# A change to a kernel

A Trainium2 kernel in raw Bass. Each change is traced through the code before it is run; then its result is given, and at the end why.

## The inputs

From the reference program:

~~~python
D_MODEL = 2048
BATCH = 1
SEQ = 512
DEPTH = 1
GRID_W = 64
CTX_LEN = 256
Q_BLOCK = 128
HEAD_DIM = 128
BRANCH_W = 512
N_BRANCHES = 4
MIX_W = N_BRANCHES * BRANCH_W
A_HEADS = 4
A_KV_HEADS = 2
B_HEADS = 4
NA_KH = 8
NA_KW = 16
C_HEADS = 4
C_KV_HEADS = 2
WINDOW = 128
D_HEADS = 4
MLA_KV_RANK = 512
MLA_NOPE = 128
MLA_ROPE = 64
MLA_V = 128
MLA_QK = MLA_NOPE + MLA_ROPE
ROPE_THETA = 10000.0
EPS = 1e-6
IN_SPLITS = (
    A_HEADS * HEAD_DIM, A_KV_HEADS * HEAD_DIM, A_KV_HEADS * HEAD_DIM, BRANCH_W,
    B_HEADS * HEAD_DIM, B_HEADS * HEAD_DIM, B_HEADS * HEAD_DIM, BRANCH_W,
    C_HEADS * HEAD_DIM, C_KV_HEADS * HEAD_DIM, C_KV_HEADS * HEAD_DIM, BRANCH_W,
    D_HEADS * MLA_QK, MLA_KV_RANK, MLA_ROPE, BRANCH_W,
)
IN_COLS = sum(IN_SPLITS)
DEPTH_2 = 2
POOL_WINDOWS = (2, 4, 8, 16)
POOL_GROUPS = len(POOL_WINDOWS)
POOL_WIDTH = D_MODEL // 2
POOL_GC = POOL_WIDTH // POOL_GROUPS
DSA_HEADS = 16
DSA_HEAD_DIM = 64
DSA_WIDTH = DSA_HEADS * DSA_HEAD_DIM
def setup_inputs(seed=0):
    out = dict(first_inputs(seed))
    for name, value in second_inputs(seed + 1).items():
        if name != "x":
            out[name + "_2"] = value
    return out
def setup_inputs(seed=0):
    import zlib
    import numpy as np
    out = dict(_drawn_inputs(seed))
    spreads = {}
    factors = {'ctx': 4.438,
     'norm_g': 8.0,
     'b_ada': 8.0,
     'a_q_g': 8.0,
     'a_k_g': 8.0,
     'b_q_g': 8.0,
     'b_k_g': 8.0,
     'b_rpb': 8.0,
     'c_q_g': 8.0,
     'c_k_g': 8.0,
     'c_sink': 8.0,
     'd_q_g': 8.0,
     'd_k_g': 8.0,
     'd_kv_g': 8.0,
     'd_w_uk': 7.342,
     'even_norm_2': 4.371,
     'even_pool_scale_2': 8.0,
     'even_q_gain_2': 8.0,
     'even_k_gain_2': 8.0,
     'odd_norm_2': 8.0,
     'odd_q_gain_2': 8.0,
     'odd_k_gain_2': 8.0,
     'odd_sinks_2': 50.979}
    for name, (base, spread) in spreads.items():
        noise = np.random.default_rng([zlib.crc32(name.encode()), seed]).standard_normal(out[name].shape)
        drawn = base * np.exp(spread * noise) if base else spread * noise
        out[name] = jnp.asarray(drawn.astype(out[name].dtype))
    for name, factor in factors.items():
        out[name] = (out[name] * factor).astype(out[name].dtype)
    return out
~~~

## The kernel

This version passes the check below. Parts that the changes do not touch are left out, as marked.

~~~python
from contextlib import ExitStack
import numpy as np
import concourse.bass as bass
from concourse import mybir
F32 = mybir.dt.float32
F32R = mybir.dt.float32r
ALU = mybir.AluOpType
ACT = mybir.ActivationFunctionType
AX = mybir.AxisListType.X
P = 128
D = 2048
KT = D // P
HALF = KT // 2
SEQ, CTX = 512, 256
TOK = SEQ + CTX
QT = SEQ // P
EPS = 1e-6
NEG = -1e30
GRID_W = 64
# ... lines 20 to 30 left out
RPB_H, RPB_W = 15, 31
RPB_FLAT = 4 * RPB_H * RPB_W + 2 * GRID_W
# ... lines 33 to 45 left out
def shape_constants():
# ... lines 47 to 50 left out
    half = np.arange(P) // 64
# ... lines 52 to 56 left out
    row, col = (tok // GRID_W).astype(np.float32), (tok % GRID_W).astype(np.float32)
# ... lines 58 to 84 left out
    cs = np.clip(qc - 8, 0, GRID_W - 16)
# ... lines 86 to 91 left out
class Group:
    def __init__(self, kind, n=SEQ, gain=None, rotate=False, ones="ones", per=HEAD, dst=None, j=0, width=P,
                 layer=0):
        self.kind, self.n, self.gain, self.rotate, self.ones, self.per = kind, n, gain, rotate, ones, per
        self.dst, self.j, self.width, self.layer = dst, j, width, layer
        self.gate_cols, self.gate_after, self.fill, self.weights = (), 0, None, None
# ... lines 98 to 104 stand in the diff
    return [(0, min(n, 512))] + ([(512, n)] if n > 512 else [])
def keys(mixer, qt):
    return TOK if mixer != "c" else CTX + P * (3 if 0 < qt < QT - 1 else 2)
# ... lines 108 to 118 left out
def plan():
    count = dict(g=0, r=0, c=0, norm=0, stage=0, aux=0, rope=0, silu=0, copy=0, fp32=0)
    landed = [0, 0]
    raw_free, acc_free = [], []
    order = []
    def group(kind, w, col, **kw):
        G = Group(kind, **kw)
        G.js = G.j % 2
        G.split = kind not in ("kn", "vn")
        G.src = (w, col) if w else None
# ... lines 129 to 139 left out
        G.c, G.cs = count["c"], count["c"] % 2
        count["c"] += 1
        G.acc_free = acc_free[G.c - 2] if G.c >= 2 else None
        if kind in ("norm", "qn", "kn", "ckv"):
# ... lines 144 to 146 left out
        if kind in ("norm", "qn", "kn", "ckv", "plain"):
# ... lines 148 to 163 left out
        if kind in ("copy", "qr", "kr", "vn", "kn"):
            G.copy = count["copy"]
            count["copy"] += 1
# ... lines 167 to 177 stand in the diff
        G = Group(kind, gain=gain, dst=dst, j=j, layer=layer)
        G.js, G.src, G.phase = j % 2, (w, col), 2
        G.t, G.g, G.r, G.c = len(late), count["g"], count["r"], count["c"]
        G.rs, G.cs = G.r % 2, G.c % 2
        for n in "grc":
            count[n] += 1
        G.raw_free, G.acc_free = raw_free[G.r - 2], acc_free[G.c - 2]
        G.dmas = 3 if kind == "ikw" else 1
        landed[G.rs] += 16 * G.dmas
        G.landed = landed[G.rs]
        raw_free.append(("lo_done", 2 * G.g + 2))
        acc_free.append(("taken", G.t + 1))
        if kind in ("norm", "kvn"):
# ... lines 191 to 194 left out
        if kind in ("norm", "kvn", "silu", "plain", "ikw"):
# ... lines 196 to 198 left out
        G.hooks, G.rounds = hooks, rounds
# ... lines 200 to 204 left out
        groups[0].fill = kw.pop("fill", None)
        order.append(("run", dict(groups=groups, **kw)))
    def stage(name, **kw):
        order.append((name, dict(kw, total=dict(count))))
    def mixer(m, c0, heads_kv, rotate):
        q, k = f"{m}_q", f"{m}_k"
        keys = [group("norm", "w_in", c0 + 512 + P * j, n=TOK, gain=k, rotate=rotate, dst="K", j=j)
# ... lines 212 to 215 left out
        if m == "c":
            gs = keys + values()
            gs += queries()
            gs += [group("silu", "w_in", c0 + 512 + 2 * P * heads_kv + P * j, j=j, dst="GATE")
                   for j in range(4)]
            for s in range(8):
# ... lines 222 to 228 stand in the diff
        if m == "a":
# ... lines 230 to 245 stand in the diff
    gs = [group("qr", "w_in", (q0 + 384 * p + 128, q0 + 384 * p + 320), j=p) for p in range(2)]
    gs2 = [group("qn", "w_in", q0 + 192 * h, gain="d_qn", j=h, dst="Q", rotate=h % 2 == 1) for h in range(4)]
    gs3 = [group("silu", "w_in", lat + 512 + 64 + P * j, j=j, dst="GATE") for j in range(4)]
    kn, vn, both = [], [], []
    for kind in ("kn", "kn", "vn", "kn", "vn", "kn", "vn", "vn", "vn", "vn"):
# ... lines 251 to 254 left out
        else:
            h = len(vn)
            vn.append(group("vn", None if h else "w_uv", 0, j=h))
            vn[h].weights = vn[0]
        both.append((kn if kind == "kn" else vn)[-1])
# ... lines 260 to 266 stand in the diff
    for j in range(8):
        after("iq", "even_w_in", E_IQ + P * j, j)
# ... lines 269 to 293 left out
    for G in late:
# ... lines 295 to 300 left out
DSA_UNITS = [(j, qt) for j in range(8) for qt in range(QT)]
# ... lines 302 to 312 left out
def build(nc, T, out):
    order, tail = plan()
    K1 = 1024
    base = 16512
    top = [0]
    def at(name, cols, off, dt=F32, rows=P):
        top[0] = max(top[0], off + 4 * cols)
        assert off + 4 * cols <= nc.sbuf_usable_end - base, name
        return nc.alloc_sbuf_tensor_at(name, [rows, cols], dt, offset=base + off)
# ... lines 322 to 339 left out
    SWAP_A, SWAP_D = const("swap_a_sb", P), const("swap_d_sb", P)
# ... lines 341 to 343 left out
    FOLD = const("fold_sb", 2)
# ... lines 345 to 351 left out
    Q, K = at("q_t", 4 * SEQ, 136 * K1), at("k_t", 4 * TOK, 144 * K1)
    V, VA = at("v_nat", 6 * 512, 156 * K1), at("v_nat_ac", 6 * 256, 150 * K1)
    GADA = [at(f"gate_ring{s}", KT * P, (156 + 8 * s) * K1) for s in range(2)]
    QR = at("q_rope", 2 * SEQ, 168 * K1)
    GATE = at("gate_t", 4 * SEQ, 172 * K1)
    PB = [at(f"p{s}", TOK, (180 + 3 * s) * K1) for s in range(2)]
    PTS = [at(f"p_t{s}", TOK, (186 + 3 * s) * K1) for s in range(2)]
    ON = [at(f"o_nat{s}", P, 192 * K1 + 512 * s) for s in range(2)]
    GROW = at("gate_rows", D, 180 * K1)
# ... lines 361 to 367 stand in the diff
    QRSQ = at("q_rope_sq", 2 * SEQ, 156 * K1)
    KR, KRSQ = at("k_rope", 2 * TOK, 0), at("k_rope_sq", TOK, 160 * K1)
# ... lines 370 to 388 left out
    PS = [at(f"pool_sum{s}", SEQ, (182 + 2 * s) * K1) for s in range(2)]
# ... lines 390 to 410 left out
    rpb_d = nc.dram_tensor("nbr_bias_dram", [GRID_W, RPB_FLAT], F32, kind="Internal").ap()
    with ExitStack() as ctx:
        ACC = ctx.enter_context(nc.psum_tensor("acc", [P, 2, 1024], F32))
        SSQ = ctx.enter_context(nc.psum_tensor("ssq", [P, 1024], F32))
        AUX = ctx.enter_context(nc.psum_tensor("aux", [P, 1024], F32))
        S = {n: ctx.enter_context(nc.semaphore(n)) for n in (
            "loaded", "loaded2", "nbr_spread", "dist_spread", "rb_in", "rb_mm", "rb_tab", "rb_stored", "x_saved", "xi0", "xi1", "xi2", "xi3", "xi4", "xi5", "xl0", "xl1", "xl2", "xl3", "o_spilled",
            "o_loaded", "raw0", "raw1", "ada0", "ada1", "ada2", "ada3", "ga0", "ga1", "nb0", "nb1", "tb0", "tb1",
            "tb2", "tb3", "out0", "out1", "rope_in", "pw_in", "tri_in",
            "x_squared", "x_root", "x_scaled", "x_turned", "x_out_dve", "x_out_act", "x_here", "x_total", "x_std", "cond_clear", "cond_ready",
            "ada_mm", "ada_row", "ada_turned", "ada_cols", "gate_mm", "gate_row", "gate_turned", "gate_taken",
# ... lines 422 to 433 left out
        def need(eng, name, value):
            if isinstance(value, int) and value <= 0:
                return
            eng.wait_ge(S[name], value)
        def release(eng, rule):
            if rule:
                need(eng, rule[0], rule[1])
# ... lines 441 to 459 left out
        for n, (name, G) in enumerate(flat):
# ... lines 461 to 465 left out
        for (n, G), (m, H) in zip(stream, stream[1:]):
# ... lines 467 to 469 left out
        for n, (name, item) in enumerate(order):
# ... lines 471 to 476 left out
        def walk(step, flush, stages):
            prev = prev2 = None
            for name, item in order:
# ... lines 480 to 486 left out
                gs = item["groups"]
# ... lines 488 to 495 left out
        def acc(G, n=None):
# ... lines 497 to 511 left out
        four = lambda b, t: tiles(X6, KT, TOK)[:, 4 * b:4 * b + 4, t * P:(t + 1) * P]
        bank = lambda b, n=512: ACC[:, b // 2, 512 * (b % 2):512 * (b % 2) + n]
# ... lines 514 to 519 stand in the diff
                   "copied": "copy", "stage_used": "stage", "staged": "stage"}
            for n in names:
                need(eng, n, total[key[n]] if n in key else total["g"] * 2)
        block = ctx.enter_context(nc.Block())
        @block.sync
        def _(sp):
            def start(item):
# ... lines 527 to 558 left out
                sp.dma_start(rpb_d, bass.AP(T["rpb"].tensor, 0, [[0, GRID_W], [1, RPB_FLAT]]))\
                  .then_inc(S["nbr_spread"], 16)
# ... lines 561 to 630 left out
        def _(act):
            A = nc.scalar
            def start(item):
# ... lines 634 to 652 left out
                def ada_row(chunk):
# ... lines 654 to 656 left out
                    A.activation(ktile(AROW, b, 512), AUX[:, 512 * b:512 * b + 512], ACT.Copy).then_inc(S["ada_row"], 1)
# ... lines 658 to 683 left out
            def cond(n):
                need(act, "cond_clear", n)
# ... lines 686 to 691 stand in the diff
                elif G.chore == "silu_a":
                    act.wait_ge(S["bias_taken"], 1)
                    act.wait_ge(S["raw_out"], 4)
                    for j in range(4):
                        g = ktile(GATE, j, SEQ)
                        A.activation(g, g, ACT.Silu, bias=BIAS[:, j:j + 1]).then_inc(S["gate_silu"], 1)
                elif G.chore == "load_b":
# ... lines 699 to 704 stand in the diff
                    for j in range(4):
                        g = ktile(GATE, j, SEQ)
                        A.activation(g, g, ACT.Silu, bias=BIAS[:, 4 + j:5 + j]).then_inc(S["gate_silu"], 1)
# ... lines 708 to 712 left out
            def post(G):
# ... lines 714 to 719 left out
                if k == "kn":
                    A.activation(SQ[:, 0:G.n], acc(G), ACT.Square).then_inc(S["staged"], 1)
                    A.activation(out_of(G), acc(G), ACT.Copy).then_inc(S["copied"], 1)
# ... lines 723 to 729 left out
                elif k == "silu":
                    if G.j == 0:
                        need(act, "o_spilled", 16 * (G.silu // 4 + 2))
                    A.activation(out_of(G), acc(G), ACT.Silu).then_inc(S["silu_done"], 1)
                elif k == "qr":
                    A.activation(ktile(QR, G.j, SEQ), acc(G), ACT.Copy)
                    A.activation(ktile(QRSQ, G.j, SEQ), acc(G), ACT.Square).then_inc(S["copied"], 1)
                elif k == "kr":
                    A.activation(KRR[:], acc(G), ACT.Copy)
                    A.activation(KRSQ[:], acc(G), ACT.Square).then_inc(S["copied"], 1)
                elif k == "vn":
                    A.activation(ktile(VD, G.j, 512), acc(G, 512), ACT.Copy).then_inc(S["copied"], 1)
# ... lines 742 to 752 left out
            def step(G, prev, prev2):
# ... lines 754 to 756 left out
                if prev is not None and prev.gate_cols and prev.gate_cols[1] % 4 == 3:
                    c = prev.gate_cols[1] // 4
                    act.wait_ge(S["gate_mm"], 4 * c + 4)
# ... lines 760 to 762 left out
                    A.activation(GROW[:, 512 * r:512 * r + 512], AUX[:, 512:1024], ACT.Copy).then_inc(S["gate_row"], 1)
# ... lines 764 to 770 left out
            def flush(prev, prev2):
                post(prev)
                if prev is not None and prev.gate_cols:
                    act.wait_ge(S["gate_mm"], 8 + KT)
                    A.activation(GROW[:, 3 * 512:], AUX[:, 512:1024], ACT.Copy).then_inc(S["gate_row"], 1)
                std(prev)
# ... lines 777 to 788 stand in the diff
                def exp(n):
# ... lines 790 to 798 stand in the diff
                        h = n // 4
                        need(act, "on_ready", u - 7)
# ... lines 801 to 804 left out
                if m == "a":
                    act.wait_ge(S["rb_stored"], 16)
                    act.dma_start(dsa_d, bass.AP(dt_d.tensor, 0, [[w, DSA_HEADS], [0, P], [1, NDIST]]))\
                       .then_inc(S["dist_spread"], 16)
# ... lines 809 to 819 stand in the diff
                    act.dma_start(tiles(OT, 12, SEQ), ot_d.rearrange("k p t -> p k t")).then_inc(S["o_loaded"], 16)
                    for half in range(2):
                        hi(tail[0], half)
                exp(0)
                for n in range(16):
                    u = U0 + n
                    nk = keys(m, n % 4)
                    act.wait_ge(S["t_ready"], u + 1)
                    need(act, "o_ready", u - 1)
                    A.activation(PTS[u % 2][:, 0:nk], SSQ[:, 0:nk], ACT.Copy).then_inc(S["pt_ready"], 1)
                    if n < 15:
                        exp(n + 1)
                    if m == "b" and n in (4, 8):
                        act.wait_ge(S["neg_ready"], U0 + n)
# ... lines 834 to 843 left out
                act.wait_ge(S["out_done"], U0 + 16)
# ... lines 845 to 849 left out
            def index(s):
                j, qt = IDX_UNITS[s]
                nk = P * (qt + 1)
# ... lines 853 to 857 left out
            def dsa(s):
                if 3 <= s < 35:
                    u = s - 3
                    nk = P * (DSA_UNITS[u][1] + 1)
# ... lines 862 to 868 left out
                if s < 32:
                    j, qt = DSA_UNITS[s]
                    nk = P * (qt + 1)
# ... lines 872 to 968 left out
        def _(pool):
            G_ = nc.gpsimd
            def start(item):
                G_.memset(CS[:], 0.0)
                G_.memset(EPS_T[:], EPS).then_inc(S["pool_link"], 1)
                blocks = item["blocks"]
                def full_sum(c):
                    pool.wait_ge(S["half_done"], 2 * blocks[4 + c].g + 2)
                    for k in range(4 * c, 4 * c + 4):
                        G_.tensor_tensor(lat(X6, k), lat(H1L, k).bitcast(F32), lat(H1H, k).bitcast(F32),
                                         ALU.add).then_inc(S["h_sum"], 1)
# ... lines 980 to 992 left out
            def side(G):
                if G is None:
                    return
                if G.kind == "norm" and G.rotate:
                    need(pool, "xn_done", G.norm + 1)
                    if G.n > SEQ:
                        G_.tensor_copy(out_of(G)[:, SEQ:G.n], XN1[:, SEQ:G.n])
                    G_.tensor_tensor(out_of(G)[:, 0:SEQ], XN1[:, 0:SEQ], cos, ALU.mult).then_inc(S["cos_done"], 1)
            def step(G, prev, prev2):
                if G.split:
# ... lines 1003 to 1006 left out
                    if G.next is not None:
                        lo(G.next, 0)
                side(prev)
# ... lines 1010 to 1025 stand in the diff
                    for k in range(12):
                        pool.wait_ge(S["o_hi"], k + 1)
                        G_.tensor_tensor(ktile(OTL, k, SEQ), ktile(OT, k, SEQ), h3(0, k).bitcast(F32),
                                         ALU.subtract).then_inc(S["o_lo"], 1)
                    return
                pool.wait_ge(S["out_done"], U0 + 16)
            def dsa(s):
                if 1 <= s <= 32:
                    u = s - 1
                    qt = DSA_UNITS[u][1]
                    nk, c = P * (qt + 1), 2 * (u % 8)
# ... lines 1037 to 1040 left out
            def swa(s):
                if 1 <= s <= 32:
# ... lines 1043 to 1045 left out
                    if tp == 0:
# ... lines 1047 to 1050 left out
                        both = p[:, :, 1, 0:256]
# ... lines 1052 to 1080 left out
        def _(dve):
# ... lines 1082 to 1177 left out
            def side(G):
                if G is None:
                    return
                if G.kind == "plain":
                    need(dve, "stage_used", G.stage + 1)
                    nt = G.n // P
                    dst = VA if G.width == 256 else V
                    Vv.tensor_copy(tiles(dst, nt, G.width)[:, :, G.j * P:(G.j + 1) * P], tiles(AUX, nt))\
                      .then_inc(S["aux_free"], 1)
            def norm(G):
# ... lines 1188 to 1196 left out
                if k == "norm" and G.rotate:
                    need(dve, "rope_done", G.rope)
                    Vv.scalar_tensor_tensor(out=XN[:, 0:G.n], in0=acc(G), scalar=gain(G), in1=RS, op0=ALU.mult,
                                            op1=ALU.mult).then_inc(S["xn_done"], 1)
                elif k == "norm":
                    Vv.scalar_tensor_tensor(out=out_of(G), in0=acc(G), scalar=gain(G), in1=RS, op0=ALU.mult,
                                            op1=ALU.mult).then_inc(S["xn_done"], 1)
                elif k in ("qn", "kn"):
# ... lines 1205 to 1207 left out
                    if k == "qn":
                        src = dst = ktile(QR, G.j // 2, SEQ)[rows]
                        g = COLS[rows, COL["d_qr"]:COL["d_qr"] + 1]
                    else:
                        src, dst = KRR[rows, :], ktile(KR, G.j // 2, TOK)[rows]
                        g = COLS[rows, COL["d_kr"]:COL["d_kr"] + 1]
                    Vv.scalar_tensor_tensor(out=dst, in0=src, scalar=g, in1=RS[rows, :], op0=ALU.mult,
                                            op1=ALU.mult).then_inc(S["xn_done"], 1)
                else:
# ... lines 1217 to 1220 left out
                    e.then_inc(S["xn_done"], 1)
            def rotate(G):
# ... lines 1223 to 1227 left out
                Vv.tensor_tensor(TMP, AUX[:, 0:SEQ], sin, ALU.mult).then_inc(S["aux_free"], 1)
                need(dve, "aux_free", G.aux + 1)
                if G.kind == "norm":
                    dst = out_of(G)[:, 0:SEQ]
                    need(dve, "cos_done", G.rope + 1)
                else:
                    dst = ktile(QR, G.j // 2, SEQ) if G.kind == "qn" else ktile(KR, G.j // 2, TOK)[:, 0:SEQ]
                    L.link(Vv.tensor_tensor(dst, dst, cos, ALU.mult))
                Vv.tensor_tensor(dst, dst, TMP, ALU.add).then_inc(S["rope_done"], 1)
                need(dve, "rope_done", G.rope + 1)
            def take_bias(r):
                dve.wait_ge(S["bias_turned"], r + 1)
                Vv.tensor_copy(BIAS[:, 4 * r:4 * r + 4].unsqueeze(2),
                               SSQ[:, 1000 + 8 * r:1008 + 8 * r].rearrange("p (j b) -> p j b", b=2)[:, :, 0:1])\
                  .then_inc(S["bias_taken"], 1)
            def step(G, prev, prev2):
# ... lines 1244 to 1278 stand in the diff
                        Vv.tensor_reduce(NG[:, c:c + 1], s[:, 0:TOK], AX, ALU.max, negate=True)\
                          .then_inc(S["neg_ready"], 1)
                        return
                    need(dve, "t_ready", u - 1)
                    if m == "b":
                        dve.wait_ge(S["bias_ready"], h + 1)
                        a = (6 - 2 * qt) * GRID_W
                        L.link(masked_max(s[:, 0:SEQ], TB[h % 2][:, a:a + SEQ], pb[:, 0:SEQ], NEG, c, c))
                        lat, first = SEQ, NEG
# ... lines 1288 to 1295 left out
                def finish(n):
# ... lines 1297 to 1300 left out
                    Vv.tensor_tensor(o, AUX[:, 512:512 + P], g, ALU.mult).then_inc(S["out_done"], 1)
                def own_lo(h):
                    dve.wait_ge(S["od_hi"], h + 1)
# ... lines 1304 to 1309 stand in the diff
                    if n < 15:
                        maxima(n + 1)
                    if n:
                        finish(n - 1)
                    if m == "d" and n > 4 and n % 4 == 2:
                        own_lo(n // 4 - 1)
                    dve.wait_ge(S["p_ready"], u + 1)
                    if m == "c":
                        L.link(Vv.tensor_tensor(SM[:, c:c + 1], SM[:, c:c + 1], ES[:, c:c + 1], ALU.add))
# ... lines 1319 to 1327 left out
                dve.wait_ge(S["out_done"], U0 + 16)
            def index(s):
                j, qt = IDX_UNITS[s]
                nk = P * (qt + 1)
# ... lines 1332 to 1374 left out
            def dsa(s):
# ... lines 1376 to 1386 left out
                if s < 32:
                    j, qt = DSA_UNITS[s]
                    nk = P * (qt + 1)
                    need(dve, "d_turned", 2 * (s - 4) + 2)
                    for half in range(2):
                        c, slot = 2 * (s % 8) + half, (2 * j + half) % 4
# ... lines 1393 to 1397 left out
                if 3 <= s < 35:
                    u = s - 3
                    nk = P * (DSA_UNITS[u][1] + 1)
# ... lines 1401 to 1590 left out
        def _(pe):
            M = nc.tensor
            def mm(out_, lhsT, rhs, start, stop):
                return M.matmul(out_, lhsT, rhs, start=start, stop=stop, skip_group_check=True)
# ... lines 1595 to 1602 left out
            def start(item):
# ... lines 1604 to 1622 left out
                def fold(chunk):
# ... lines 1624 to 1659 left out
            def first(G):
                if G is None:
                    return
                SQ, k = SQ1, G.kind
                if k in ("norm", "qn", "kn", "ckv"):
                    need(pe, "staged", G.stage + 1)
                    if k != "ckv" or G.j == 0:
                        need(pe, "std_done", G.norm)
                    if k == "kn":
                        need(pe, "copied", G.rope_keys.copy + 1)
                    for a, b in spans(G.n):
                        more = k in ("qn", "kn")
                        e = mm(SSQ[:, a:b], ONES[:], SQ[:, a:b], k != "ckv" or G.j == 0,
                               (G.j == 3) if k == "ckv" else not more)
                        if more:
                            rows = slice(64 * (G.j % 2), 64 * (G.j % 2) + 64)
                            sq = ktile(QRSQ, G.j // 2, SEQ) if k == "qn" else KRSQ
                            e = mm(SSQ[:, a:b], ONES[rows, :], sq[rows, a:b], False, True)
                    e.then_inc(S["stage_used"], 1)
                elif k == "plain":
                    need(pe, "staged", G.stage + 1)
# ... lines 1681 to 1686 stand in the diff
            def second(G):
                if G is None:
                    return
                if G.rotate:
                    need(pe, "xn_done", G.norm + 1)
                    need(pe, "aux_free", G.aux)
                    src, swap = {"norm": lambda: (XN1[:, 0:SEQ], SWAP_A),
                                 "qn": lambda: (ktile(QR, G.j // 2, SEQ), SWAP_D),
                                 "kn": lambda: (ktile(KR, G.j // 2, TOK)[:, 0:SEQ], SWAP_D)}[G.kind]()
                    mm(AUX[:, 0:SEQ], swap[:], src, True, True).then_inc(S["perm_done"], 1)
            def step(G, prev, prev2):
# ... lines 1698 to 1715 left out
                else:
                    hh, hl, n = H1H, H1L, TOK
                    for half in range(2):
                        need(pe, "lo_done", 2 * G.g + half + 1)
                        for k8 in range(HALF):
# ... lines 1721 to 1723 left out
                            w = (ktile(WH[half], k8, P), ktile(WL[half], k8, P))
                            for m, (wt, ht) in enumerate(((w[0], hh), (w[0], hl), (w[1], hh))):
# ... lines 1726 to 1731 stand in the diff
                second(prev)
                for g in G.gate_cols:
# ... lines 1734 to 1736 left out
                    elif g % 4 == 0:
                        pe.wait_ge(S["gate_row"], g // 4)
                    if g == 8:
                        pe.wait_ge(S["cond_ready"], 2)
                        need(pe, "aux_free", G.gate_after)
# ... lines 1742 to 1766 stand in the diff
                    u, h, qt = U0 + n, n // 4, n % 4
                    kv = h // 2 if m in "ac" else h
# ... lines 1769 to 1771 left out
                    parts, at_ = [], 0
                    for a, b in ((lo_key, hi_key), (SEQ, TOK)):
                        while a < b:
                            w = min(b - a, 512 - at_ % 512)
# ... lines 1776 to 1782 stand in the diff
                            e = mm(dst, ktile(QR, h // 2, SEQ)[rows, qt * P:(qt + 1) * P],
                                   ktile(KR, h // 2, TOK)[rows, key:key + w], False, True)
                    e.then_inc(S["s_ready"], 1)
                def out_turn(n):
                    u = U0 + n
# ... lines 1788 to 1795 stand in the diff
                    pe.wait_ge(S["p_ready"], u + 1)
                    need(pe, "pt_ready", u)
                    for b in range(nb):
# ... lines 1799 to 1801 left out
                        scores(n + 2)
                    if n:
# ... lines 1804 to 1809 stand in the diff
                        tile = lat0 + b if b < nb - 2 else QT + b - (nb - 2)
# ... lines 1811 to 1819 stand in the diff
                if s == 0:
# ... lines 1821 to 1824 left out
                for half in range(2):
                    rows = slice(64 * half, 64 * half + 64)
                    mm((AUX, SSQ)[s % 2][:, 512 * half:512 * half + nk], IQ[rows, j * SEQ + qt * P:j * SEQ + (qt + 1) * P],
                       IK[rows, 0:nk], True, True).then_inc(S["i_scored"], 1)
            def dsa(s):
# ... lines 1830 to 1840 left out
                if s < 32:
                    j, qt = DSA_UNITS[s]
                    nk = P * (qt + 1)
# ... lines 1844 to 1855 left out
                if 3 <= s < 35:
                    u = s - 3
                    qt = DSA_UNITS[u][1]
                    nk = P * (qt + 1)
# ... lines 1860 to 1868 left out
            def swa(s):
                if s >= 3:
# ... lines 1871 to 1877 left out
                    for tl in range(2):
                        t, at_ = 2 * tp + tl, (u % 2) * 512 + tl * P
# ... lines 1880 to 1911 left out
            def late(item):
                unit = dict(index=index, dsa=dsa, swa=swa)
                def first(G):
                    k = G.kind
                    if k in ("norm", "kvn"):
                        pe.wait_ge(S["sq_made"], G.norm + 1)
                        need(pe, "std_made", G.norm)
                        mm(SSQ[:, 0:SEQ], ONES64[:], scratch(G)[0][:], True, True).then_inc(S["sq_summed"], 1)
                    if k == "kvn":
                        pe.wait_ge(S["py_done"], 8)
                        for t in range(QT):
                            e = turn(AUX[:, t * 64:(t + 1) * 64], Y[G.y][64:128, t * P:(t + 1) * P], slice(64, 128))
                        e.then_inc(S["y_turned"], 1)
                    if k == "ikw":
                        pe.wait_ge(S["taken"], G.t + 1)
                        for t in range(QT):
                            e = turn(AUX[:, t * 16:(t + 1) * 16], Y[G.y][64:80, t * P:(t + 1) * P], slice(64, 80))
                        e.then_inc(S["y_turned"], 1)
                    if k == "plain":
                        pe.wait_ge(S["taken"], G.t + 1)
                        need(pe, "y_copied", 2 + G.j)
                        for t in range(QT):
                            e = turn(AUX[:, t * P:(t + 1) * P], Y[G.y][:, t * P:(t + 1) * P])
                        e.then_inc(S["y_turned"], 1)
                    if k == "wout" and G.j == KT - 1:
                        pe.wait_ge(S["sum_done"], KT * (G.layer + 1))
                        mm(SSQ[:, 0:SEQ], ONES[:], SUMN[:], True, True).then_inc(S["x_total"], 1)
                    if k == "final":
                        final_turn(G)
# ... lines 1941 to 1946 left out
                def second(G):
                    if G.kind == "pin" and G.j % 2:
                        pe.wait_ge(S["pooled"], G.j + 1)
                        pe.wait_ge(S["i_relu"], 24)
                        need(pe, "py_done", G.j - 1)
                        pe.wait_ge(S["pw_in"], 16)
                        for b in range(2):
                            for ct in range(2):
                                at_ = (G.j - 1 + ct) * 256 + b * P
                                e = mm(AUX[:, b * 512:(b + 1) * 512], PW[:, at_:at_ + P], PL[(G.j - 1 + ct) % 4][:],
                                       ct == 0, ct == 1)
                        e.then_inc(S["pool_mm"], 1)
# ... lines 1959 to 1978 left out
                for G in item["groups"]:
                    release(pe, G.acc_free)
                    at_first = 5 if prev is not None and prev.kind == "wout" else 3
                    for k in range(KT):
                        half, k8 = k // HALF, k % HALF
# ... lines 1984 to 1987 left out
                        for m, (wt, ht) in enumerate(((WH, hh), (WH, hl), (WL, hh))):
# ... lines 1989 to 1994 stand in the diff
                            x_turn(G)
                        if k == KT - 1 and prev is not None:
                            second(prev)
# ... lines 1998 to 2038 left out
~~~

## The check

Each version is built for the chip and then run in the instruction-level simulator with its race detector on. The run must end, and the outputs must be finite and agree with the reference within bounds. A version can fail by a data race, a semaphore race, a deadlock, NaN or inf, wrong values, a read of memory that it has not written, or a refusal by the build. The simulator fills memory that was never written with NaN and refuses most reads of bytes that still belong to an earlier tile.

## Change 1, to the kernel above

~~~diff
--- before.py
+++ after.py
@@ -98,7 +98,7 @@
         self.src, self.dmas, self.raw_free, self.landed, self.rs, self.cs, self.split = None, 0, None, 0, 0, 0, True
         self.g = self.r = self.c = self.norm = self.stage = self.aux = self.rope = self.silu = 0
         self.copy = self.resid = self.fp32 = 0
-        self.fold, self.chore, self.first_use = None, None, False
+        self.fold, self.chore, self.first_use, self.after_turns = None, None, False, 0
         self.phase, self.next, self.primed, self.whole = 1, None, False, False
         self.t = self.y = self.hooks = self.rounds = self.gate_before = 0
 def spans(n):
@@ -167,11 +167,13 @@
         if kind in ("kn", "vn"):
             G.fp32 = count["fp32"]
             count["fp32"] += 1
+        G.emptied = None
         acc_free.append({"norm": ("xn_done", G.norm + 1),
                          "qn": ("xn_done", G.norm + 1),
                          "ckv": ("staged", G.stage + 1),
                          "plain": ("staged", G.stage + 1),
                          "silu": ("silu_done", G.silu + 1)}.get(kind, ("copied", G.copy + 1)))
+        G.emptied = acc_free[G.c]
         return G
     late = []
     def after(kind, w, col, j, layer=0, dst=None, gain=None, hooks=(), rounds=0):
@@ -222,7 +224,9 @@
                 gs[4 + s].gate_cols = (8 + 2 * s, 9 + 2 * s)
                 gs[4 + s].gate_after = gs[3].aux + 1
             gs[0].chore = gs[1].chore = "cond"
+            gs[6].fold, gs[8].fold, gs[10].fold = 2, 3, 4
             gs[0].chore = "clear"
+            gs[2].after_turns = 32
             return gs
         gs = keys + queries()
         gs += values()
@@ -230,16 +234,17 @@
             for s in range(4):
                 gs[2 + s].gate_cols = (2 * s, 2 * s + 1)
                 gs[2 + s].gate_after = 0
-            gs[5].fold, gs[7].fold = 0, 1
+            gs[5].fold, gs[6].fold = 0, 1
             gs[7].chore, gs[6].first_use = "silu_a", True
         else:
-            gs[1].chore, gs[9].chore = "load_b", "silu_b"
+            gs[1].chore, gs[3].chore, gs[7].chore, gs[9].chore = "load_b", "bias_in", "bias_add", "silu_b"
+            gs[8].after_turns = 16
         return gs
     blocks = [group("block", "w_in", c, j=b) for c in (A0 + 1024, B0 + 1536) for b in range(4)]
     stage("start", blocks=blocks)
     for m, c0, kv, rotate in (("a", A0, 2, True), ("b", B0, 4, False), ("c", C0, 2, True)):
         run(mixer(m, c0, kv, rotate), fill=0 if m == "a" else None)
-        stage("attend", mixer=m)
+        stage("attend", mixer=m, last=order[-1][1]["groups"][-2:])
     q0, lat = D0, D0 + 768
     gs4 = [group("kr", "w_in", lat + 512, n=TOK, j=0)]
     gs5 = [group("ckv", "w_in", lat + P * j, n=TOK, j=j) for j in range(4)]
@@ -260,7 +265,7 @@
     raw_free[kn[0].r] = ("fp32_done", kn[-1].fp32 + 1)
     raw_free[vn[0].r] = ("fp32_done", vn[-1].fp32 + 1)
     run(gs4 + gs5 + gs + gs2 + gs3 + both)
-    stage("attend", mixer="d")
+    stage("attend", mixer="d", last=both[-2:], keys=kn)
     at4 = lambda name, first: tuple((4 * q + 4, name, first + q) for q in range(4))
     for j in range(KT):
         after("wout", "w_out", P * j, j)
@@ -361,7 +366,7 @@
     CKV = at("ckv_t", 4 * TOK, 180 * K1)
     SQ1, RS1 = at("staged1", TOK, 193 * K1), at("rstd1", TOK, 196 * K1)
     XN1, TMP1 = at("normed1", TOK, 199 * K1), at("rotated1", SEQ, 202 * K1)
-    TB = [at(f"nbr_bias{s}", 14 * GRID_W, 193 * K1 + 3584 * s) for s in range(2)]
+    TB = [at(f"nbr_bias{s}", 14 * GRID_W, (168 + 31 * s) * K1) for s in range(2)]
     MASKS = at("masks_sb", 3 * P + CTX + GRID_W, 204 * K1)
     WIN, ZERO, COLM = MASKS[:, 0:384], MASKS[:, 384:640], MASKS[:, 640:704]
     KRR = at("k_rope_raw", TOK, 204 * K1)
@@ -514,6 +519,7 @@
         CHUNK = [SCALE + 4 * c for c in range(4)] + [SHIFT + 4 * c for c in range(4)]
         lat = lambda t, k: t[:, k * TOK:k * TOK + SEQ]
         ctxt = lambda t, k: t[:, k * TOK + SEQ:(k + 1) * TOK]
+        slot = lambda item, u: (u + 1 + item["last"][1].cs) % 2
         FIRST_U = {"a": 0, "b": 16, "c": 32, "d": 48}
         def settled(eng, total, names):
             key = {"xn_done": "norm", "rope_done": "rope", "silu_done": "silu", "aux_free": "aux",
@@ -686,6 +692,12 @@
                 A.activation(CS[:].rearrange("p (k c) -> p k c", c=32)[:, :, 0:2],
                              COLS[:, COL["cond"]:COL["cond"] + 32].rearrange("p (k b) -> p k b", b=2), ACT.Silu)\
                  .then_inc(S["cond_ready"], 1)
+            def nbr(h):
+                for r in range(2):
+                    act.dma_start(
+                        TB[h % 2][64 * r:64 * r + 64, :].rearrange("p (v c) -> p v c", c=GRID_W),
+                        bass.AP(rpb_d.tensor, GRID_W + h * RPB_H * RPB_W + (1 - r) * RPB_W + 15,
+                                [[RPB_FLAT - 1, GRID_W], [RPB_W, 14], [1, GRID_W]])).then_inc(S[f"nb{h % 2}"], 16)
             def chore(G):
                 if G.chore == "cond":
                     cond(1)
@@ -699,6 +711,11 @@
                     act.wait_ge(S["gb_saved"], 16)
                     act.wait_ge(S["o_spilled"], 16)
                     act.dma_start(tiles(GATE, 4, SEQ), gb_d.rearrange("k p t -> p k t")).then_inc(S["gb_in"], 16)
+                elif G.chore == "bias_in":
+                    act.wait_ge(S["nbr_spread"], 16)
+                    act.wait_ge(S["gate_mm"], 8)
+                    nbr(0)
+                    nbr(1)
                 elif G.chore == "silu_b":
                     act.wait_ge(S["bias_taken"], 2)
                     act.wait_ge(S["gb_in"], 16)
@@ -777,12 +794,6 @@
             def attend(item):
                 m = item["mixer"]
                 U0 = FIRST_U[m]
-                def nbr(h):
-                    for r in range(2):
-                        act.dma_start(
-                            TB[h % 2][64 * r:64 * r + 64, :].rearrange("p (v c) -> p v c", c=GRID_W),
-                            bass.AP(rpb_d.tensor, GRID_W + h * RPB_H * RPB_W + (1 - r) * RPB_W + 15,
-                                    [[RPB_FLAT - 1, GRID_W], [RPB_W, 14], [1, GRID_W]])).then_inc(S[f"nb{h % 2}"], 16)
                 def own_hi(h):
                     act.wait_ge(S["out_done"], U0 + 4 * h + 4)
                     A.activation(h3(0, 12 + h), ktile(OT, 12 + h, SEQ), ACT.Copy).then_inc(S["od_hi"], 1)
@@ -790,9 +801,11 @@
                     u = U0 + n
                     nk = keys(m, n % 4)
                     act.wait_ge(S["neg_ready"], u + 1)
+                    if m == "c" and n == 0:
+                        act.wait_ge(S["bias_turned"], 6)
                     c = u % 8
                     need(act, "t_ready", u - 1)
-                    src = ACC[:, u % 2, 0:nk] if m in "ad" else PB[u % 2][:, 0:nk]
+                    src = ACC[:, slot(item, u), 0:nk] if m in "ad" else PB[u % 2][:, 0:nk]
                     e = A.activation(PB[u % 2][:, 0:nk], src, ACT.Exp, bias=NG[:, c:c + 1],
                                      accum_out=SM[:, c:c + 1])
                     if m == "c":
@@ -809,11 +822,6 @@
                 if m == "c":
                     act.dma_start(swa_d, bass.AP(dt_d.tensor, NDIST, [[w, BIAS_HEADS], [0, P], [1, NDIST_W]]))\
                        .then_inc(S["dist_spread"], 16)
-                if m == "b":
-                    act.wait_ge(S["nbr_spread"], 16)
-                    settled(act, item["total"], ("xn_done", "rope_done", "stage_used", "aux_free"))
-                    nbr(0)
-                    nbr(1)
                 if m == "d":
                     settled(act, item["total"], ("xn_done", "half_done"))
                     act.wait_ge(S["o_spilled"], 48)
@@ -1010,16 +1018,21 @@
                 if G.chore == "clear":
                     pool.wait_ge(S["out_done"], FIRST_U["b"] + 16)
                     G_.memset(CS[:], 0.0).then_inc(S["cond_clear"], 1)
+                if G.chore == "bias_add":
+                    for h in (0, 1):
+                        add_columns(h)
+            def add_columns(h):
+                tb = TB[h % 2][:].rearrange("p (v c) -> p v c", c=GRID_W)
+                pool.wait_ge(S[f"nb{h % 2}"], 32 * (h // 2 + 1))
+                G_.tensor_tensor(tb, tb, COLM.unsqueeze(1).to_broadcast([P, 14, GRID_W]), ALU.add)\
+                  .then_inc(S["bias_ready"], 1)
             step.eng = pool
             def attend(item):
                 m = item["mixer"]
                 U0 = FIRST_U[m]
                 if m == "b":
-                    for h in range(4):
-                        tb = TB[h % 2][:].rearrange("p (v c) -> p v c", c=GRID_W)
-                        pool.wait_ge(S[f"nb{h % 2}"], 32 * (h // 2 + 1))
-                        G_.tensor_tensor(tb, tb, COLM.unsqueeze(1).to_broadcast([P, 14, GRID_W]), ALU.add)\
-                          .then_inc(S["bias_ready"], 1)
+                    for h in (2, 3):
+                        add_columns(h)
                 if m == "d":
                     for half in range(2):
                         lo(tail[0], half)
@@ -1244,35 +1257,34 @@
                 rotate(prev2)
                 side(prev)
                 norm(prev)
-                if prev is not None and prev.fold is not None:
+                if prev is not None and prev.fold in (0, 1):
                     take_bias(prev.fold)
             step.eng = dve
             def flush(prev, prev2):
                 rotate(prev2)
-                side(prev)
                 norm(prev)
                 rotate(prev)
-                if prev is not None and prev.fold is not None:
-                    take_bias(prev.fold)
             def masked_max(psum, bias, pb, first, c, c2):
                 return Vv.tensor_tensor_reduce(out=pb, in0=psum, in1=bias, scale=1.0, scalar=first, op0=ALU.add,
                                                op1=ALU.max, accum_out=MX[:, c2:c2 + 1])
             def attend(item):
                 m = item["mixer"]
                 U0 = FIRST_U[m]
-                settled(dve, item["total"], ("silu_done",))
-                if m in "ab":
-                    dve.wait_ge(S["gate_silu"], 4 if m == "a" else 8)
-                if m == "c":
-                    dve.wait_ge(S["gate_turned"], 1)
+                def gates():
+                    settled(dve, item["total"], ("silu_done",))
+                    if m in "ab":
+                        dve.wait_ge(S["gate_silu"], 4 if m == "a" else 8)
+                    if m != "c":
+                        return
+                    dve.wait_ge(S["bias_turned"], 6)
                     n = 2 * KT
                     Vv.tensor_tensor(ADA[:, 4 * KT:6 * KT].rearrange("p (g b) -> p g b", b=2),
-                                     AUX[:, 640:640 + n].rearrange("p (g b) -> p g b", b=2),
+                                     SSQ[:, 960:960 + n].rearrange("p (g b) -> p g b", b=2),
                                      COLS[:, COL["b_ada"] + 2 * KT:COL["b_ada"] + 3 * KT].unsqueeze(2)
                                      .to_broadcast([P, KT, 2]), ALU.add).then_inc(S["gate_taken"], 1)
                 def maxima(n):
                     u, h, qt = U0 + n, n // 4, n % 4
-                    c, s = u % 8, ACC[:, u % 2, :]
+                    c, s = u % 8, ACC[:, slot(item, u), :]
                     pb = PB[u % 2]
                     dve.wait_ge(S["s_ready"], u + 1)
                     if m in "ad":
@@ -1304,6 +1316,8 @@
                     Vv.tensor_tensor(ktile(OTL, 12 + h, SEQ), ktile(OT, 12 + h, SEQ), h3(0, 12 + h).bitcast(F32),
                                      ALU.subtract).then_inc(S["od_lo"], 1)
                 maxima(0)
+                side(item["last"][1])
+                gates()
                 for n in range(16):
                     u = U0 + n
                     c = u % 8
@@ -1681,6 +1695,7 @@
                     need(pe, "aux_free", G.aux)
                     if G.first_use:
                         pe.wait_ge(S["gate_row"], 2)
+                    need(pe, "out_done", G.after_turns)
                     for t in range(G.n // P):
                         e = turn(AUX[:, t * P:(t + 1) * P], SQ[:, t * P:(t + 1) * P])
                     e.then_inc(S["stage_used"], 1)
@@ -1726,6 +1741,8 @@
                                 for a, b in spans(G.n):
                                     e = mm(acc(G)[:, a:b], wt, ht[:, k * n + a:k * n + b],
                                            k == 0 and m == 0, k == KT - 1 and m == 2)
+                            if half == 0 and k8 == 1:
+                                finish_turns()
                             if half == 0 and k8 == 2:
                                 first(prev)
                         e.then_inc(S["half_done"], 1)
@@ -1742,25 +1759,29 @@
                     pe.wait_ge(S[f"ga{g % 2}"], 16 * (g // 2 + 1))
                     ada_piece(AUX[:, 512:1024], GADA[g % 2], g % 4).then_inc(S["gate_mm"], 1)
                 if G.fold is not None:
-                    pe.wait_ge(S["gate_row"], G.fold + 1)
-                    for j in range(4):
-                        e = mm(SSQ[:, 1000 + 8 * G.fold + 2 * j:1002 + 8 * G.fold + 2 * j],
-                               GROW[:, 512 * G.fold + j * P:512 * G.fold + (j + 1) * P], FOLD[:], True, True)
-                    e.then_inc(S["bias_turned"], 1)
+                    fold_row(G.fold)
+            def fold_row(r):
+                at_, row = (1000 + 8 * r, r) if r < 2 else (960 + 8 * (r - 2), r - 2)
+                pe.wait_ge(S["gate_row"], r + 1)
+                need(pe, "bias_taken", min(r, 2))
+                for j in range(4):
+                    e = mm(SSQ[:, at_ + 2 * j:at_ + 2 * j + 2], GROW[:, 512 * row + j * P:512 * row + (j + 1) * P],
+                           FOLD[:], True, True)
+                e.then_inc(S["bias_turned"], 1)
             step.eng = pe
+            held = []
             def flush(prev, prev2):
-                first(prev)
-                second(prev)
+                if prev.kind != "plain":
+                    first(prev)
+                    second(prev)
+            def finish_turns():
+                while held:
+                    held.pop()(15)
             def attend(item):
                 m = item["mixer"]
                 U0 = FIRST_U[m]
-                settled(pe, item["total"], ("xn_done", "rope_done", "silu_done", "aux_free", "copied"))
-                if m == "c":
-                    pe.wait_ge(S["gate_row"], 6)
-                    for g in range(KT):
-                        e = mm(AUX[:, 640 + 2 * g:642 + 2 * g], GROW[:, g * P:(g + 1) * P], FOLD[:], True, True)
-                    e.then_inc(S["gate_turned"], 1)
-                    pe.wait_ge(S["gate_taken"], 1)
+                last = item["last"]
+                settled(pe, item["total"], ("xn_done", "rope_done"))
                 vv, width = (VA, 256) if m in "ac" else (V if m == "b" else VD, 512)
                 kk = KD if m == "d" else K
                 def scores(n):
@@ -1776,7 +1797,7 @@
                             parts.append((at_, a, w))
                             at_, a = at_ + w, a + w
                     for c, key, w in parts:
-                        dst = ACC[:, u % 2, c:c + w]
+                        dst = ACC[:, slot(item, u), c:c + w]
                         e = mm(dst, q, kk[:, kv * TOK + key:kv * TOK + key + w], True, m != "d")
                         if m == "d":
                             rows = slice(64 * (h % 2), 64 * (h % 2) + 64)
@@ -1788,8 +1809,16 @@
                     pe.wait_ge(S["on_ready"], u + 1)
                     need(pe, "out_done", u)
                     turn(AUX[:, 512:512 + P], ON[u % 2][:]).then_inc(S["turned"], 1)
+                release(pe, last[0].emptied)
                 scores(0)
+                if last[1].kind == "plain":
+                    first(last[1])
+                if m == "c":
+                    fold_row(5)
+                release(pe, last[1].emptied)
                 scores(1)
+                if m == "c":
+                    pe.wait_ge(S["gate_taken"], 1)
                 for n in range(16):
                     u, h, qt = U0 + n, n // 4, n % 4
                     nb = keys(m, qt) // P
@@ -1804,6 +1833,8 @@
                         out_turn(n - 1)
                     pe.wait_ge(S["pt_ready"], u + 1)
                     need(pe, "on_ready", u)
+                    if n == 0:
+                        settled(pe, item["total"], ("aux_free", "copied"))
                     kv = h // 2 if m in "ac" else h
                     lat0 = 0 if m != "c" else max(0, qt - 1)
                     for b in range(nb):
@@ -1811,9 +1842,7 @@
                         e = mm(AUX[:, 0:P], PTS[u % 2][:, b * P:(b + 1) * P],
                                vv[:, tile * width + kv * P:tile * width + (kv + 1) * P], b == 0, b == nb - 1)
                     e.then_inc(S["o_ready"], 1)
-                out_turn(15)
-                if m != "d":
-                    pe.wait_ge(S["out_done"], U0 + 16)
+                held.append(out_turn)
             def index(s):
                 j, qt = IDX_UNITS[s]
                 nk = P * (qt + 1)
@@ -1989,6 +2018,8 @@
                             e = mm(acc(G), ktile(wt[half], k8, P), ht, k == 0 and m == 0, k == KT - 1 and m == 2)
                         if k8 == HALF - 1:
                             e.then_inc(S["half_done"], 1)
+                        if k == 1:
+                            finish_turns()
                         if k == at_first and prev is not None:
                             first(prev)
                         if k == 11 and G.kind == "wout" and G.layer == 0:
~~~

### Trace

**Step 1. Hunks in order.**
1. `Group` gains `after_turns`.
2. `plan` records `emptied`, the rule that frees a group's ACC slot.
3. Mixer c: folds 2, 3, 4 on gs[6], gs[8], gs[10]; `after_turns = 32` on gs[2].
4. Mixer a: fold 1 moves from gs[7] to gs[6]. Mixer b: chores `bias_in`, `bias_add`; `after_turns = 16` on gs[8]. `attend` gets `last`.
5. Mixer d: `last=both[-2:]` and an item `keys`.
6. TB0 moves to 168K and TB1 to 199K.
7. `slot` chooses the score buffer.
8. ACT: `nbr` moves up, `bias_in` issues it, and `exp` uses `slot` and a wait in c.
9. Pool: `add_columns` for heads 0 and 1 runs in a step.
10. DVE: last `side`, gate settling and ADA follow `maxima(0)`; ADA reads SSQ 960.
11. PE: `fold_row`, `held`, `finish_turns`; the waits of `attend` are split.

**Step 2. TB placement.** Each TB is 14·64·4 = 3584 bytes. TB0 covers 168K to 171.5K. V is 6·512·4 = 12K from 156K, so it ends exactly at 168K, and GATE begins at 172K. `GADA[1]` is 8K from 164K, so TB0 lies on it. The first DMA is behind `act.wait_ge(S["gate_mm"], 8)`, and eight pieces are all of mixer a's, so the last read of GADA[1] there has completed. QR at 168K belongs to mixer d.

TB1 covers 199K to 202.5K, over XN1 and the head of TMP1. Mixer b has rotate False and uses neither. Mixer a's readers end in `rope_done`, which PE settles before its scores, and ACT has passed `act.wait_ge(S["out_done"], U0 + 16)` before b's steps. Ordered. The GADA reload for g=9 is on a left-out line; that buffer also overlaps b's V, whose last read (unit 31) comes after TB0's last read (unit 27), so any order that protects V protects TB0.

**Step 3. TB semaphores.** nb0 gets 32 from `nbr(0)`, nb1 32 from `nbr(1)`, and Pool adds the columns in gs[7], counting bias_ready to 2. ACT's reload at n=4 follows neg_ready 20, which needs units 16 to 19 and hence bias_ready 1. So nb0's second 32 cannot meet Pool's first wait. At n=8, neg_ready 24 needs bias_ready 2, which protects nb1. Heads 2 and 3 wait for 64 in `attend`. DVE waits `h + 1`, in the same count order. No mixed increments.

**Step 4. Score slots.** U0 is always even. Unit U0 gets `(1 + cs_last) % 2`, the slot of last[0]; unit U0+1 gets last[1]'s. `release(pe, last[0].emptied)` precedes `scores(0)`, and `release(pe, last[1].emptied)` precedes `scores(1)`. For plain this is `staged`, for silu `silu_done`, for vn `copied`. At the end, unit U0+14 holds the slot that the next group (cs flipped) writes. PE at n=15 waits for pt_ready of U0+16, and ACT issues exp(14) and exp(15) before that copy. The following group's slot held unit U0+15, whose exp is also earlier on ACT. Both slots are drained.

**Step 5. Does `scores(0)` in d read KD too early?** `copied` is no longer settled at the start. But `last[0]` is the second-last vn, and its rule asks for copied = total − 1. All four kn copies precede the last four vn on ACT, so the raw keys are in KD; DVE's norm of KD in place and the QR and KR rotations are behind xn_done and rope_done. VD's last copy is waited at n==0, before the value matmul. Closed.

**Step 6. Last plain group in a and b.** PE's flush skips it. PE: `scores(0)`, `first(last[1])`, `scores(1)`. DVE: `maxima(0)`, then `side(last[1])`, which waits stage_used. PE's `first` wants `staged` from ACT's post, and aux_free from `side(last[0])`, done in the last step. There is no cycle. V is read after `settled(pe, ..., ("aux_free", "copied"))` at n==0, which counts that side. In b, `maxima(0)` needs bias_ready 1, from Pool's gs[7]; available.

**Step 7. Folds in a.** gs[5] carries columns 6 and 7; ACT copies row 1 in step gs[6]; PE's `fold_row(1)` at the end of step gs[6] waits gate_row 2, and also bias_taken 1. DVE takes bias 0 in step gs[6] after norm(gs[5]), which PE's `first(gs[5])` and ACT's std feed earlier in that step. DVE takes bias 1 in step gs[7], since prev is gs[6]; flush no longer has to. Before PE's attention transposes write SSQ bank 1, ACT's exp has needed neg_ready, which DVE increments after this take. Closed.

**Step 8. Folds in c.** Rows 2 to 5 land at 960, 968, 976, 984, each j at +2j: column 960+2g, as the ADA read expects, with every fold `start=True`. Queries write SSQ 0:512 only, so bank 1 stays untouched after the key groups. gate_row 3, 4, 5 are ready for gs[6], gs[8], gs[10], the same values that `g % 4 == 0` waits for in those steps. Row 5 waits gate_row 6, which ACT's flush supplies after gate_mm 24. DVE reads after bias_turned 6 (2 + 4), and PE waits gate_taken 1 before any transpose into SSQ.

Does anything overwrite GROW first? GROW is 180K to 188K and row 3 is 186K to 188K, under PTS0. `maxima(0)` writes the first 512 columns of PB0 (180K to 182K), row 0, after s_ready, and MATMULs complete in program order (the Trainium skill, TensorE page), so that fold is done. PTS0 is written after t_ready, after `fold_row(5)`. ACT's exp waits bias_turned 6 besides. Safe.

**Step 9. The held turn.** `out_turn(15)` is popped in the next group at half 0, k8 = 1, while ACT and, in a, b and c, Pool stand at out_done U0+16 and DVE stands in `finish(15)` at turned U0+16. PE must reach k8 = 1 without them, so it needs lo_done of half 0 only. Pool's step has `lo(G.next, 0)`, one step early. Whether `next` crosses to the next mixer is set on left-out lines 461 to 469; the zip over all of `stream` points that way, but the printed lines do not settle it. For d, `hi(tail[0], half)` and `lo(tail[0], half)` are in `attend`, and Pool needs o_hi before its return, so k = 0 and 1 can run; od_hi for head 3 is wanted only at k = 15.

AUX bank 1: the held turn writes 512:640, which DVE reads in `finish(15)`. The next writers there are the six-tile transposes: gs[8] in b waits 16, gs[2] in c waits 32. c's rotations use bank 0, whose last reader precedes on_ready. In d bank 1 is unused until `out_turn`, which needs out_done u. Closed. `held.pop()` keeps the right U0 through the closure.

**Step 10. Legality.** The ADA add takes one PSUM operand (SSQ) and one SBUF operand. Pool's column add touches SBUF only. New names `nbr`, `add_columns`, `fold_row` and `finish_turns` are defined before the emission calls them.

**Step 11. Weighing.** No fault was found. The remaining doubt is the half-0 priming across mixers, which would be a deadlock if absent. The riskiest new access is the early TB0 DMA over GADA[1], closed by `act.wait_ge(S["gate_mm"], 8)`. The forecast is a pass.

Verdict before the run: it passes the check (chance of passing: 82 in 100).

### Result

The version passed the check. It also gave the right result on a Trainium2 chip.

## Why change 1 passed

A near version failed with a data race:

~~~text
RaceCondition: Single-core race (core 0)
WRITE(p0_94) without proper synchronization with prior op READ(gate_rows_100) which is PE instruction #1283, but this WRITE is only synchronized with PE instructions through #1276.
Prior Instruction I-10249 :  PE Matmult wait:S[gate_row]>=2 out=[dt.float32@ssq_set+1008:[[1024, 128], [1, 2]]] in=[dt.float32@fold_sb_74_set:[[2, 128], [1, 2]], dt.float32@gate_rows_100_set+512:[[2048, 128], [1, 128]]] start_tensor_calc=True stop_tensor_calc=True tile_size=(128, 128) tile_position=(0, 0) 
[cut]
~~~

From that version to this one (the hunks that bear on the fault; 4 others are left out):

~~~diff
--- before.py
+++ after.py
@@ -225,4 +225,5 @@
                 gs[4 + s].gate_after = gs[3].aux + 1
             gs[0].chore = gs[1].chore = "cond"
+            gs[6].fold, gs[8].fold, gs[10].fold = 2, 3, 4
             gs[0].chore = "clear"
             gs[2].after_turns = 32
@@ -234,5 +235,5 @@
                 gs[2 + s].gate_cols = (2 * s, 2 * s + 1)
                 gs[2 + s].gate_after = 0
-            gs[5].fold, gs[7].fold = 0, 1
+            gs[5].fold, gs[6].fold = 0, 1
             gs[7].chore, gs[6].first_use = "silu_a", True
         else:
@@ -801,4 +802,6 @@
                     nk = keys(m, n % 4)
                     act.wait_ge(S["neg_ready"], u + 1)
+                    if m == "c" and n == 0:
+                        act.wait_ge(S["bias_turned"], 6)
                     c = u % 8
                     need(act, "t_ready", u - 1)
@@ -1759,13 +1759,14 @@
                     pe.wait_ge(S[f"ga{g % 2}"], 16 * (g // 2 + 1))
                     ada_piece(AUX[:, 512:1024], GADA[g % 2], g % 4).then_inc(S["gate_mm"], 1)
-                if G.kind != "plain":
-                    fold_bias(G)
-            def fold_bias(G):
                 if G.fold is not None:
-                    pe.wait_ge(S["gate_row"], G.fold + 1)
-                    for j in range(4):
-                        e = mm(SSQ[:, 1000 + 8 * G.fold + 2 * j:1002 + 8 * G.fold + 2 * j],
-                               GROW[:, 512 * G.fold + j * P:512 * G.fold + (j + 1) * P], FOLD[:], True, True)
-                    e.then_inc(S["bias_turned"], 1)
+                    fold_row(G.fold)
+            def fold_row(r):
+                at_, row = (1000 + 8 * r, r) if r < 2 else (960 + 8 * (r - 2), r - 2)
+                pe.wait_ge(S["gate_row"], r + 1)
+                need(pe, "bias_taken", min(r, 2))
+                for j in range(4):
+                    e = mm(SSQ[:, at_ + 2 * j:at_ + 2 * j + 2], GROW[:, 512 * row + j * P:512 * row + (j + 1) * P],
+                           FOLD[:], True, True)
+                e.then_inc(S["bias_turned"], 1)
             step.eng = pe
             held = []
@@ -1782,10 +1783,4 @@
                 last = item["last"]
                 settled(pe, item["total"], ("xn_done", "rope_done"))
-                def gate_columns():
-                    pe.wait_ge(S["gate_row"], 6)
-                    settled(pe, item["total"], ("aux_free",))
-                    for g in range(KT):
-                        e = mm(AUX[:, 640 + 2 * g:642 + 2 * g], GROW[:, g * P:(g + 1) * P], FOLD[:], True, True)
-                    e.then_inc(S["gate_turned"], 1)
                 vv, width = (VA, 256) if m in "ac" else (V if m == "b" else VD, 512)
                 kk = KD if m == "d" else K
@@ -1819,9 +1814,10 @@
                 if last[1].kind == "plain":
                     first(last[1])
-                    fold_bias(last[1])
                 if m == "c":
-                    gate_columns()
+                    fold_row(5)
                 release(pe, last[1].emptied)
                 scores(1)
+                if m == "c":
+                    pe.wait_ge(S["gate_taken"], 1)
                 for n in range(16):
                     u, h, qt = U0 + n, n // 4, n % 4
~~~

The fragile place is GROW, 8K from 180K, which shares bytes with the attention buffers: PB0 covers 180K to 183K, so row 0 and half of row 1 (182K to 184K).

In the near version fold 1 sat on `gs[7]`, a's last group and plain. `if G.kind != "plain"` skipped it in the step, and `fold_bias(last[1])` issued it after `scores(0)`. The message fits this: #1276 is likely the end of `scores(0)`, six transposes follow, and #1283 is fold 1's j=0 matmul (ssq+1008, gate_rows+512). The writer is cut off. Mixer a's maxima write no `pb`, so it is likely ACT's `exp(0)`, which is ordered behind `scores(0)` only.

`gs[5].fold, gs[6].fold = 0, 1` now issues that read in gs[6]'s step. The chain s_ready, neg_ready, exp covers it, because MATMULs complete in program order (a skill page's rule).

In c, `gate_columns()` read all of GROW after `scores(0)`, the same exposure (not run). Folds 2 to 4 now precede the scores. Row 3 (186K to 188K) lies only under PTS0, and `act.wait_ge(S["bias_turned"], 6)` holds ACT back.

The trace in hindsight. The forecast was right. Step 8 decided most of it: it laid PB0 and PTS0 over GROW's rows and found the order for mixer c. 

One gap: step 7 closed fold 1 on SSQ alone and did not set PB0 against GROW row 1 in mixer a, where the near version raced. Its own fact, that `fold_row(1)` stands in gs[6]'s step before `scores(0)`, closes that too. Step 11 named TB0 over GADA[1] as the riskiest access; the near run points to GROW.

Step 9 rested on left-out lines for the priming across mixers, and the pass settles that there is no deadlock. Step 2's reload of GADA[1] for g=9 was also unseen; the race detector reported nothing there.

To carry over. When a matmul is moved behind the one whose semaphore starts the next phase, check whether that phase writes bytes which share an address with the moved matmul's operand. Do this for each mixer separately.
